# Scratch tile of the post-mix norm where the last scan chunk overlaps the start of the feed-forward

A Trainium2 kernel in Tile, reviewed for correctness before it was run.

## The reference

~~~python
import math
import jax, jax.numpy as jnp
from jax import lax
import numpy as np
D_MODEL = 1024
BATCH = 1
SEQ = 2048
DEPTH = 1
GRID_W = 64
CTX_LEN = 256
D_MIX = D_MODEL
F_WIDTH = D_MIX // 4
N_FGROUPS = 4
FGROUP_DIM = F_WIDTH // N_FGROUPS
SSD_WIDTH = D_MIX - F_WIDTH
SSD_HEAD_DIM = 64
SSD_HEADS = SSD_WIDTH // SSD_HEAD_DIM
SSD_GROUPS = 4
HEADS_PER_GROUP = SSD_HEADS // SSD_GROUPS
D_STATE = 128
BC_WIDTH = SSD_GROUPS * D_STATE
CONV_DIM = SSD_WIDTH + 2 * BC_WIDTH
D_CONV = 7
CHUNK = 128
XBC_OFF = F_WIDTH + SSD_WIDTH
IN_WIDTH = XBC_OFF + CONV_DIM + 2 * SSD_HEADS
D_FF = -(-8 * D_MODEL // (3 * 256)) * 256
N_MOD = 6
EPS = 1e-6
kernel_name = 'fourier_ssd_hybrid_prefix_block'
def rms_norm(x, g):
    xf = x.astype(jnp.float32)
    y = xf * lax.rsqrt(jnp.mean(xf * xf, axis=-1, keepdims=True) + EPS)
    return (y * g.astype(jnp.float32)).astype(x.dtype)
def modulate(h, shift, scale):
    return h * (1 + scale) + shift
def conv_rows(u, w, bias, rows, row_len):
    b, L, ch = u.shape
    half = D_CONV // 2
    up = jnp.pad(u.reshape(b, rows, row_len, ch), ((0, 0), (0, 0), (half, half), (0, 0)))
    out = bias
    for k in range(D_CONV):
        out = out + up[:, :, k:k + row_len, :] * w[:, k]
    return out.reshape(b, L, ch)
def fourier_mix(u):
    b, L, _ = u.shape
    ug = u.reshape(b, L, N_FGROUPS, FGROUP_DIM).astype(jnp.float32)
    yf = jnp.fft.fft2(ug, axes=(1, 3), norm='ortho').real
    return yf.reshape(b, L, F_WIDTH).astype(u.dtype)
def ssd_scan(xdt, dA, Bm, Cm, h0, with_output):
    b, L = xdt.shape[:2]
    nc = L // CHUNK
    xq = xdt.reshape(b, nc, CHUNK, SSD_GROUPS, HEADS_PER_GROUP, SSD_HEAD_DIM)
    aq = dA.reshape(b, nc, CHUNK, SSD_GROUPS, HEADS_PER_GROUP)
    Bq = Bm.reshape(b, nc, CHUNK, SSD_GROUPS, D_STATE)
    Cq = Cm.reshape(b, nc, CHUNK, SSD_GROUPS, D_STATE)
    a_cs = jnp.cumsum(aq, axis=2)
    a_end = a_cs[:, :, -1]
    st = jnp.einsum('bcsgn,bcsgr,bcsgrp->bcgrpn', Bq, jnp.exp(a_end[:, :, None] - a_cs), xq)
    def step(h, inp):
        s_c, a_c = inp
        return jnp.exp(a_c)[..., None, None] * h + s_c, h
    h_fin, h_in = lax.scan(step, h0, (jnp.moveaxis(st, 1, 0), jnp.moveaxis(a_end, 1, 0)))
    if not with_output:
        return None, h_fin
    h_in = jnp.moveaxis(h_in, 0, 1)
    seg = a_cs[:, :, :, None] - a_cs[:, :, None]
    lower = jnp.tril(jnp.ones((CHUNK, CHUNK), dtype=bool))[:, :, None, None]
    decay = jnp.exp(jnp.where(lower, seg, -jnp.inf))
    scores = jnp.einsum('bcqgn,bcsgn->bcqsg', Cq, Bq)
    y_diag = jnp.einsum('bcqsg,bcqsgr,bcsgrp->bcqgrp', scores, decay, xq)
    y_off = jnp.einsum('bcqgn,bcgrpn,bcqgr->bcqgrp', Cq, h_in, jnp.exp(a_cs))
    return (y_diag + y_off).reshape(b, L, SSD_HEADS, SSD_HEAD_DIM), h_fin
def ssd_direction(xs, Bm, Cm, dt_raw, dt_bias, a_log, h0, with_output):
    b, L, _ = xs.shape
    dt = jax.nn.softplus(dt_raw.astype(jnp.float32) + dt_bias.astype(jnp.float32))
    dA = dt * -jnp.exp(a_log.astype(jnp.float32))
    xdt = xs.reshape(b, L, SSD_HEADS, SSD_HEAD_DIM) * dt[..., None]
    return ssd_scan(xdt, dA, Bm.reshape(b, L, SSD_GROUPS, D_STATE),
                    Cm.reshape(b, L, SSD_GROUPS, D_STATE), h0, with_output)
def ssd_bidir(xs, Bm, Cm, dt_raw, dt_bias, a_log, h0_fwd, h0_bwd, with_output):
    flip = lambda t: jnp.flip(t, axis=1)
    y_f, h_f = ssd_direction(xs, Bm, Cm, dt_raw[..., :SSD_HEADS], dt_bias[0], a_log[0], h0_fwd, with_output)
    y_b, h_b = ssd_direction(flip(xs), flip(Bm), flip(Cm), flip(dt_raw[..., SSD_HEADS:]),
                             dt_bias[1], a_log[1], h0_bwd, with_output)
    y = y_f + flip(y_b) if with_output else None
    return y, h_f, h_b
def mixer_inputs(h, w_in, conv_w, conv_b, rows, row_len, full):
    p = h @ (w_in if full else w_in[:, XBC_OFF:])
    if full:
        u_f, z, rest = p[..., :F_WIDTH], p[..., F_WIDTH:XBC_OFF], p[..., XBC_OFF:]
    else:
        u_f, z, rest = None, None, p
    xbc = jax.nn.silu(conv_rows(rest[..., :CONV_DIM], conv_w, conv_b, rows, row_len))
    dt_raw = rest[..., CONV_DIM:]
    xs = xbc[..., :SSD_WIDTH]
    Bm = xbc[..., SSD_WIDTH:SSD_WIDTH + BC_WIDTH]
    Cm = xbc[..., SSD_WIDTH + BC_WIDTH:]
    return u_f, z, xs, Bm, Cm, dt_raw
def mixer_output(u_f, z, xs, y, d_skip, g_ssd, w_out):
    b, L, _ = xs.shape
    y = y + xs.reshape(b, L, SSD_HEADS, SSD_HEAD_DIM) * d_skip[:, None]
    y = y.reshape(b, L, SSD_WIDTH).astype(xs.dtype)
    y = rms_norm(y * jax.nn.silu(z), g_ssd)
    return jnp.concatenate([fourier_mix(u_f), y], axis=-1) @ w_out
def swiglu(h, w_gate, w_up, w_down):
    return (jax.nn.silu(h @ w_gate) * (h @ w_up)) @ w_down
def setup_inputs(seed: int = 0) -> dict:
    key = jax.random.key(seed)
    ks = jax.random.split(key, 24)
    nrm = lambda k, shape, fan_in: jax.random.normal(k, shape, jnp.float32) * fan_in ** -0.5
    gain = lambda k, n: 1.0 + 0.05 * jax.random.normal(k, (DEPTH, n), jnp.float32)
    dt0 = jnp.exp(jax.random.uniform(ks[10], (DEPTH, 2, SSD_HEADS), jnp.float32)
                  * (math.log(0.1) - math.log(0.001)) + math.log(0.001))
    return {
        'x': jax.random.normal(ks[0], (BATCH, SEQ, D_MODEL), jnp.float32),
        'c': jax.random.normal(ks[1], (BATCH, D_MODEL), jnp.float32),
        'ctx': jax.random.normal(ks[2], (BATCH, CTX_LEN, D_MODEL), jnp.float32),
        'c_ctx': jax.random.normal(ks[3], (D_MODEL,), jnp.float32),
        'w_ada': nrm(ks[4], (DEPTH, D_MODEL, N_MOD * D_MODEL), D_MODEL),
        'b_ada': 0.01 * jax.random.normal(ks[5], (DEPTH, N_MOD * D_MODEL), jnp.float32),
        'g_pre_mix': gain(ks[6], D_MODEL),
        'g_post_mix': gain(ks[7], D_MODEL),
        'g_pre_ffn': gain(ks[8], D_MODEL),
        'g_post_ffn': gain(ks[9], D_MODEL),
        'w_in': nrm(ks[11], (DEPTH, D_MODEL, IN_WIDTH), D_MODEL),
        'conv_w': nrm(ks[12], (DEPTH, CONV_DIM, D_CONV), D_CONV),
        'conv_b': 0.01 * jax.random.normal(ks[13], (DEPTH, CONV_DIM), jnp.float32),
        'dt_bias': dt0 + jnp.log(-jnp.expm1(-dt0)),
        'a_log': jnp.log(jax.random.uniform(ks[14], (DEPTH, 2, SSD_HEADS), jnp.float32, 1.0, 16.0)),
        'd_skip': 1.0 + 0.1 * jax.random.normal(ks[15], (DEPTH, SSD_HEADS), jnp.float32),
        'g_ssd': gain(ks[16], SSD_WIDTH),
        'w_out': nrm(ks[17], (DEPTH, D_MIX, D_MODEL), D_MIX),
        'w_gate': nrm(ks[18], (DEPTH, D_MODEL, D_FF), D_MODEL),
        'w_up': nrm(ks[19], (DEPTH, D_MODEL, D_FF), D_MODEL),
        'w_down': nrm(ks[20], (DEPTH, D_FF, D_MODEL), D_FF),
    }
def reference(x, c, ctx, c_ctx, w_ada, b_ada, g_pre_mix, g_post_mix, g_pre_ffn, g_post_ffn,
              w_in, conv_w, conv_b, dt_bias, a_log, d_skip, g_ssd, w_out, w_gate, w_up, w_down):
    b = x.shape[0]
    rows = x.shape[1] // GRID_W
    ctx_len = ctx.shape[1]
    h0 = jnp.zeros((b, SSD_GROUPS, HEADS_PER_GROUP, SSD_HEAD_DIM, D_STATE), jnp.float32)
    for l in range(DEPTH):
        keep_ctx = l + 1 < DEPTH
        mx = (jax.nn.silu(c) @ w_ada[l] + b_ada[l])[:, None, :]
        sm_x, cm_x, gm_x, sf_x, cf_x, gf_x = jnp.split(mx, N_MOD, axis=-1)
        mc = jax.nn.silu(c_ctx) @ w_ada[l] + b_ada[l]
        sm_c, cm_c, gm_c, sf_c, cf_c, gf_c = jnp.split(mc, N_MOD, axis=-1)
        hc = modulate(rms_norm(ctx, g_pre_mix[l]), sm_c, cm_c)
        uf_c, z_c, xs_c, B_c, C_c, dt_c = mixer_inputs(hc, w_in[l], conv_w[l], conv_b[l], 1, ctx_len, keep_ctx)
        y_c, hf_c, hb_c = ssd_bidir(xs_c, B_c, C_c, dt_c, dt_bias[l], a_log[l], h0, h0, keep_ctx)
        hx = modulate(rms_norm(x, g_pre_mix[l]), sm_x, cm_x)
        uf_x, z_x, xs_x, B_x, C_x, dt_x = mixer_inputs(hx, w_in[l], conv_w[l], conv_b[l], rows, GRID_W, True)
        y_x, _, _ = ssd_bidir(xs_x, B_x, C_x, dt_x, dt_bias[l], a_log[l], hf_c, hb_c, True)
        x = x + gm_x * rms_norm(mixer_output(uf_x, z_x, xs_x, y_x, d_skip[l], g_ssd[l], w_out[l]), g_post_mix[l])
        hx2 = modulate(rms_norm(x, g_pre_ffn[l]), sf_x, cf_x)
        x = x + gf_x * rms_norm(swiglu(hx2, w_gate[l], w_up[l], w_down[l]), g_post_ffn[l])
        if keep_ctx:
            out_c = mixer_output(uf_c, z_c, xs_c, y_c, d_skip[l], g_ssd[l], w_out[l])
            ctx = ctx + gm_c * rms_norm(out_c, g_post_mix[l])
            hc2 = modulate(rms_norm(ctx, g_pre_ffn[l]), sf_c, cf_c)
            ctx = ctx + gf_c * rms_norm(swiglu(hc2, w_gate[l], w_up[l], w_down[l]), g_post_ffn[l])
    return x
_drawn_inputs = setup_inputs
def setup_inputs(seed=0):
    import zlib
    import numpy as np
    out = dict(_drawn_inputs(seed))
    spreads = {}
    factors = {'ctx': 5.439, 'c_ctx': 3.494, 'b_ada': 3.351, 'conv_b': 8.0, 'd_skip': 27.769}
    for name, (base, spread) in spreads.items():
        noise = np.random.default_rng([zlib.crc32(name.encode()), seed]).standard_normal(out[name].shape)
        drawn = base * np.exp(spread * noise) if base else spread * noise
        out[name] = __import__('jax').numpy.asarray(drawn.astype(out[name].dtype))
    for name, factor in factors.items():
        out[name] = (out[name] * factor).astype(out[name].dtype)
    return out
~~~

## The kernel before

This version deadlocked:

~~~text
DeadlockException: Deadlock detected!
Tile xn_9617 (needed by I-9618, InstDMACopy from kernel.py::982) is waiting for a slot of tag 'xt' of pool 'ta' (bufs=2); all of that tag's slots are held by xn_9458, xn_9529.
Tile raw_9371 (needed by I-9372, InstDMACopy from kernel.py::172) is waiting for a slot of tag 'raw' (without tag= or offset=, a tile's tag is its name) of pool 'wp' (bufs=4); all of that tag's slots are held by raw_9083, raw_9144, raw_9242, raw_9269.
Tile slot_9364 (needed by I-9365, InstTensorCopy from kernel.py::113) is waiting for a slot of tag 'q' of pool 'p3' (bufs=3); all of that tag's slots are held by rows_9140, slot_9127, slot_9137.
If the tiles on a line above must be live at the same time, raise bufs= for their tag or give some of them another tag.
  line 1695, in kernel: with tile.TileContext(nc) as tc:
~~~

Parts that the change does not touch are left out, as marked.

~~~python
import heapq
import math
from contextlib import ExitStack
from types import SimpleNamespace
import numpy as np
import concourse.bass as bass
import concourse.tile as tile
from concourse import mybir
from concourse._compat import with_exitstack
F32 = mybir.dt.float32
F32R = mybir.dt.float32r
BF16 = mybir.dt.bfloat16
I32 = mybir.dt.int32
AF = mybir.ActivationFunctionType
ALU = mybir.AluOpType
PSUM = bass.MemoryType.PSUM
DRAM = bass.MemoryType.DRAM
P = 128
D = 1024
KD = D // P
SEQ = 2048
CTX = 256
NCH = SEQ // P
HALF = 1024
ROW = 64
UF0, Z0, X0, B0, C0, DT0 = 0, 256, 1024, 1792, 2304, 2816
XB, BB, CB, ZB = 6, 4, 4, 6
NH = 12
HD = 64
NG = 4
HPG = 3
GW = HPG * HD
DFF = 2816
NF = DFF // P
EPS = 1e-6
# ... lines 36 to 59 left out
class Pace:
# ... lines 61 to 79 left out
    def step(self, chain):
        self.t = chain.t
        wait = next(chain.gen, self)
        chain.done = wait is self
        chain.t = self.t + (0.0 if chain.done else wait or 0.0)
        self.t = self.now
# ... lines 86 to 92 left out
    def drain(self, *chains):
        self.forced += 1
        for chain in chains:
            while not chain.done:
                issued = self.issued
                self.step(chain)
                if self.issued == issued and not chain.done and self.heap:
                    other = heapq.heappop(self.heap)[2]
                    if not other.done:
                        if other is not chain:
                            self.step(other)
                        if not other.done:
# ... lines 105 to 131 left out
def fourier_ssd_block(ctx, tc, a):
    nc = tc.nc
    pace = Pace()
    V, S, G, T = (Paced(e, n, pace) for e, n in
# ... lines 136 to 147 left out
    cp = ctx.enter_context(tc.tile_pool(name="cp", bufs=1))
    sm = ctx.enter_context(tc.tile_pool(name="sm", bufs=1))
    dp = ctx.enter_context(tc.tile_pool(name="dp", bufs=1, space=DRAM))
    pms = ExitStack()
    pm = pms.enter_context(tc.tile_pool(name="pm", bufs=2, space=PSUM))
    ap = ctx.enter_context(tc.tile_pool(name="ap", bufs=2))
    wp = ctx.enter_context(tc.tile_pool(name="wp", bufs=2))
    gs = ExitStack()
    cq = gs.enter_context(tc.tile_pool(name="cq", bufs=1))
    g_ = gs.enter_context(tc.tile_pool(name="g", bufs=2))
    pxs = ExitStack()
    px = pxs.enter_context(tc.tile_pool(name="px", bufs=2, space=PSUM))
    def mm():
        return pm.tile([P, 2, 512], F32, tag="mm", name="mm")
    def pair():
        return px.tile([P, 2, 512], F32, tag="y", name="y", bufs=1)
    def bank():
        return px.tile([P, 512], F32, tag="a", name="a")
    def act(slot, dt=F32R, shape=(P, KD, 512)):
        return ap.tile(list(shape), dt, tag=slot, name="act" + slot)
    def scratch(name, shape):
        return dp.tile(shape, F32, tag=name, name=name)
    def wload(src, shape):
        raw = wp.tile(shape, F32, tag="raw", name="raw", bufs=4)
        dma(raw, src)
        return raw
    def wparts(raw, shape, engine=V, first=None, pool=wp, tags=("hi", "lo")):
        hi = pool.tile(shape, F32R, tag=tags[0], name="hi")
        (first.tensor_copy if first else S.copy)(hi, raw)
        lo = pool.tile(shape, F32R, tag=tags[1], name="lo")
# ... lines 178 to 181 left out
    def rsqrt_steps(ssq, n, scale, out):
        ms = sm.tile([P, n], F32, tag="rq_ms", name="rq_ms", bufs=4)
        V.tensor_scalar(ms, ssq, scale, EPS, ALU.mult, ALU.add)
        yield
        y = sm.tile([P, n], F32, tag="rq_y", name="rq_y", bufs=7)
# ... lines 187 to 199 left out
    ident = cp.tile([P, P], F32, name="ident")
    put(ident, a["k_c"][:, 0:P])
    kc = cq.tile([P, 2 * P + 24 + 256], F32, name="kc")
# ... lines 203 to 205 left out
    ones = cp.tile([P, P], F32, name="ones")
    V.memset(ones, 1.0)
    mhalf = cp.tile([P, 4], F32, name="mhalf")
    V.memset(mhalf, -0.5)
    def load_rows(pool, src, tags=("xt",) * 4):
        xt = []
        for t, rows in enumerate(src):
            xx = pool.tile([P, D], F32, tag=tags[t], name="xt", bufs=4 if tags[t] == "xt" else 2)
# ... lines 214 to 216 left out
    def norm_steps(pool, xt, junk="v"):
        n = len(xt)
        ssq = pool.tile([P, 4], F32, tag="ssq", name="ssq")
        for t in range(n):
            jk = pool.tile([P, D], BF16, tag=junk, name="junk")
            S.activation(jk, xt[t], AF.Square, accum_out=ssq[:, t : t + 1])
            yield
        rs = []
# ... lines 225 to 229 left out
    def modulate_steps(pool, xt, hi, lo, scol, shcol, psum, tags=("v",), share=False, ks=range(KD)):
        n = len(xt)
        w = n * P
        for k in ks:
# ... lines 234 to 236 left out
            v = pool.tile([P, 512], F32, tag=tags[k % len(tags)], name="v")
# ... lines 238 to 247 left out
    crow = g_.tile([16, P], F32, tag="v", name="crow")
# ... lines 249 to 254 left out
    ccol = cp.tile([P, 16], F32, name="ccol")
    V.tensor_copy(ccol, pt[:, 0:16])
    ccol2 = ccol.rearrange("p (j k) -> p k j", j=2)
    vrow = g_.tile([44, P], F32, tag="v", name="vrow")
# ... lines 259 to 262 left out
    aneg = cp.tile([P, 24], F32, name="aneg")
    put(aneg, a["a_log"].rearrange("l d h -> (l d h)").partition_broadcast(P))
    vcol = cp.tile([P, 44], F32, name="vcol")
    gpre, gssd, convb, bcol = vcol[:, 0:8], vcol[:, 8:14], vcol[:, 14:28], vcol[:, 28:44]
    c32 = g_.tile([P, KD, 32], F32, tag="lh", name="c32", bufs=1)
# ... lines 268 to 273 left out
    mcs = cp.tile([P, 2, 16], F32, name="mcs")
# ... lines 275 to 296 left out
    def ada_steps():
        for i in range(4):
            acc = g_.tile([P, D], F32, tag="adacc", name="adacc", bufs=1)
            for kb in range(KD):
                wa = wp.tile([P, D], F32, tag="raw", name="adaw", bufs=4)
                dma(wa, w_ada[kb * P : (kb + 1) * P, (2 + i) * D : (3 + i) * D])
                yield 4.0
                while pace.window is False:
                    yield 0.3
                pace.window = pace.window and False
# ... lines 307 to 312 left out
            br = wp.tile([1, D], F32, tag="raw", name="br", bufs=4)
# ... lines 314 to 320 left out
            if i != 1:
                gr = wp.tile([1, D], F32, tag="raw", name="gr", bufs=4)
# ... lines 323 to 329 left out
    lda = cq.tile([P, NCH, 24], F32, name="lda")
    eacs = cq.tile([P, NCH, 24], F32, name="eacs")
    dtb1 = cq.tile([P, NCH, NH], F32, name="dtb1")
    scs = cq.tile([P, NCH + 2, 24], F32, name="scs")
    hdec = cq.tile([P, NCH + 2, 24], F32, name="hdec")
# ... lines 335 to 347 left out
    def project(w, acts, half=None, beside=None):
        ps = mm()
        for i, act_i in enumerate(acts):
            for k in range(KD):
# ... lines 352 to 354 left out
                if k == 5 and act_i[2] == 512:
                    pace.window = pace.window is not None
                pace.due()
            pace.window = pace.window and False
# ... lines 359 to 361 left out
    def dt_section(acts, sec):
# ... lines 363 to 374 left out
        sb = g_.tile([48, HALF], F32, tag="tok", name="dt_sb")
        S.copy(sb[:, 0 : nch * P], ps[0:48].rearrange("p a b -> p (a b)")[:, 0 : nch * P])
        dtp = g_.tile([P, 6, 192], F32, tag="dtp", name="dtp", bufs=1)
# ... lines 378 to 427 left out
        if sec < 2:
# ... lines 429 to 435 left out
            at = g_.tile([96, 2, P], F32, tag="v", name="dt_at")
# ... lines 437 to 441 left out
    def conv(ps, n, row, j, res):
        long = n == HALF
        u = g_.tile([P, n], F32, tag="u" if long else "l_cT", name="u")
        convs.append(u)
        S.copy(u, ps[:, 0:n])
        acc = g_.tile([P, n], F32, tag="acc" if long else "sc", name="acc")
# ... lines 448 to 451 left out
        for k in (2, 4, 1, 5, 0, 6):
            off = k - 3
            w = row - abs(off)
            o, i = max(0, -off), max(0, off)
            while convs[0] is not u:
                yield 0.1
            V.scalar_tensor_tensor(ar[:, :, o : o + w], ur[:, :, i : i + w], convw[:, j, k : k + 1],
# ... lines 459 to 464 left out
    def to_tokens(acc, n, dst, j):
        nt = n // P
        st = g_.tile([P, HALF], F32, tag="tok", name="tok")[:, 0:n]
# ... lines 468 to 475 left out
    def column_block(kind, j, sec, ps):
# ... lines 477 to 490 left out
        elif kind == "z":
            sz = g_.tile([P, HALF], F32, tag="tok", name="sz")
# ... lines 493 to 495 left out
        elif kind == "u":
            uf = g_.tile([P, HALF], F32, tag="tok", name="uf")
# ... lines 498 to 504 left out
    def weighted(ci, d, xt):
        xd = g_.tile([P, NH * HD], F32, tag="xd", name="xd", bufs=1)
        G.tensor_tensor(heads(xd), heads(xt), hb(scs[:, ci, d * NH : (d + 1) * NH]), op=ALU.mult)
        return xd
    def chunk_state(ci, d, xd, bt, h_prev, h, ahead=None):
        es = slice(d * NH, (d + 1) * NH)
        if h_prev is not None:
            G.tensor_tensor(heads(h), heads(h_prev), hb(hdec[:, ci, es]), op=ALU.mult)
        yield
        for hh in range(2):
# ... lines 515 to 519 left out
            hv = h[:, hh * 2 * GW : (hh + 1) * 2 * GW]
            if h_prev is None:
                V.tensor_copy(hv, ps[:, 0 : 2 * GW])
            else:
# ... lines 524 to 528 left out
    def new_h():
        return g_.tile([P, NH * HD], F32, tag="h", name="h")
    hstate = {"f": None, "b": None}
    hbfin_d = scratch("hbfin", [P, NH * HD])
    def load_tok(c):
        sec, i = (2, c - NCH) if c >= NCH else divmod(c, 8)
        xt = g_.tile([P, NH * HD], F32, tag="l_x", name="l_x")
        dma(xt, xtok_d[sec][i])
        bt = g_.tile([P, BB * P], F32, tag="l_b", name="l_b")
        dma(bt, btok_d[sec][i])
        return xt, bt
    def scan_steps(sec):
        if sec == 2:
# ... lines 542 to 548 left out
            h = g_.tile([P, NH * HD], F32, tag="dtp", name="hc", bufs=1)
# ... lines 550 to 568 left out
    def spare():
        yield
        while not (pace.hurry or pace.forced) and pace.busy["DVE"] > pace.now + 1.2:
            yield 0.1
    def butterfly(dst, src, pool):
        s = pool[:, 0:2, :]
        d = pool[:, 2:4, :]
        G.tensor_tensor(d, src[:, 0:2, :], src[:, 2:4, :], op=ALU.subtract)
        V.tensor_tensor(s, src[:, 0:2, :], src[:, 2:4, :], op=ALU.add)
# ... lines 578 to 586 left out
    def fourier_steps():
        tt = act("B", F32, (P, 4, 4, 256))
        wk = act("B", F32, (P, 4, 4, 256))
        for fb in range(2):
# ... lines 591 to 619 left out
            for p in range(4):
                kf = g_.tile([P, 4, 2, P], F32, tag="xt", name="kf", bufs=4)
                dma(kf, a["k_f"][:, p])
                gg = g_.tile([P, 4, 256], F32, tag="xt", name="gg", bufs=4)
# ... lines 624 to 660 left out
    PAIRS = ((3, 2), (1, 0))
    NJ = NF // 2
    GATE_UP = (w_gate, w_up)
    TOGETHER = ((0, 0), (0, NJ - 1), (1, 0))
# ... lines 665 to 685 left out
    def weight_block(j, m, i):
# ... lines 687 to 692 left out
        if i == 1:
            s1, s2 = (ta[0].tile([P, 4, P], F32, tag="ws", name="ws", bufs=4) for _ in range(2))
# ... lines 695 to 699 left out
        if i == 2:
            s = ta[0].tile([P, 4, P], F32, tag="ws", name="ws", bufs=4)
# ... lines 702 to 705 left out
        return s
    ta = []
    def make(kind, p, j, m, i):
        if kind == "d":
# ... lines 710 to 712 left out
        w = wp.tile([P, 2, 4, P], F32R, tag=("hi", "lo")[pos[1] % 2], name="wa")
# ... lines 714 to 718 left out
    ORDER = ((1, 2, 6, 7, 4, 5, 3), (1, 6, 7, 4, 5, 3, 2))
    PIECE = {1: 0, 2: 1, 4: 2, 5: 3, 6: 4, 7: 5, 3: 6}
    SHARE = (("A", (11, 0), (11, 1)), ("A", (21, 0), (21, 1)), ("q", (11, 2), (22, 2)), ("B", (21, 2), (12, 2)),
# ... lines 722 to 725 left out
    def qslot(shape, dt=F32):
        return ff.p3.tile(list(shape), dt, tag="q", name="slot")
# ... lines 728 to 738 left out
    def hidden_loads(ahead):
        while hpos[0] < min(hpos[1] + ahead + 1, 14 * ((NJ + 1) // 2)):
# ... lines 741 to 743 left out
            raw = wp.tile([P, 2, 512], F32, tag="raw", name="hraw", bufs=4)
# ... lines 745 to 747 left out
    def down_parts(p, i, f):
# ... lines 749 to 752 left out
        def temp():
            return ta[0].tile([P, 512], F32, tag="ws", name="wt", bufs=4)
# ... lines 755 to 770 left out
        w = wp.tile([P, 2, 512], F32R, tag=("hi", "lo")[pos[1] % 2], name="wd")
# ... lines 772 to 775 left out
        h = ta[0].tile([P, 2, 512], F32R, tag=tag, name="hd", bufs=bufs)
# ... lines 777 to 788 left out
    mcol = cp.tile([P, 16], F32, name="mcol")
    wo_hi, wo_lo, hs = [], [], {}
    ordered = {mybir.EngineType.PE, mybir.EngineType.DVE, mybir.EngineType.Activation, mybir.EngineType.Pool}
    def chunk_loads(c, fourier=True):
# ... lines 793 to 796 left out
        ch.hf = g_.tile([P, NH * HD], F32, tag="lh", name="l_h", bufs=1)
        dma(ch.hf, hin_d[c])
        ch.bT = g_.tile([P, BB, P], F32, tag="v", name="l_bT")
        dma(ch.bT, bT_d[s].rearrange("g n q -> n g q")[:, :, cs])
        ch.cT = g_.tile([P, CB, P], F32, tag="l_cT", name="l_cT")
        dma(ch.cT, cT_d[s].rearrange("g n q -> n g q")[:, :, cs])
        off = g_.tile([P, D], F32, tag="u", name="off")
# ... lines 804 to 811 left out
    def gate_load(ch):
        s, i = divmod(ch.c, 8)
        src = szT_d[s].rearrange("j f q -> f j q")[:, :, i * P : (i + 1) * P]
        ch.sz = g_.tile([P, ZB, P], F32, tag="tok", name="l_sz")
# ... lines 816 to 820 left out
    def decay_loads(ch):
# ... lines 822 to 824 left out
        for g in range(NG):
            ab = g_.tile([P, 2, HPG, P], F32, tag="xt", name="ab", bufs=4)
# ... lines 827 to 829 left out
    def fourier_split(ch):
        ch.yh = wp.tile([P, KD, P], F32R, tag="hi", name="yh")
        ch.yl = wp.tile([P, KD, P], F32R, tag="lo", name="yl")
# ... lines 833 to 840 left out
    def scores(ch):
# ... lines 842 to 845 left out
        ch.sc = g_.tile([P, NG, P], F32, tag="sc", name="sc")
        S.copy(ch.sc.rearrange("p g q -> p (g q)"), ps)
        dg = g_.tile([P, NG, P], F32, tag="v", name="dg")
        ch.ds = g_.tile([P, NG], F32, tag="ds", name="ds")
# ... lines 850 to 852 left out
    def state_terms(ch):
        ch.offb = g_.tile([P, NH * HD], F32, tag="adacc", name="offb", bufs=1)
# ... lines 855 to 865 left out
        ps = pair()
        for hh in range(2):
            products(ps[:, hh, :], ch.h, hh)
        V.tensor_tensor(ch.offb.rearrange("p (a h e) -> p a h e", a=2, e=HD),
                        ps[:, :, 0 : 2 * GW].rearrange("p a (h e) -> p a h e", e=HD),
                        eacs[:, ch.c, NH:].rearrange("p (a h) -> p a h", a=2).unsqueeze(3).to_broadcast([P, 2, 6, HD]),
                        op=ALU.mult)
        yield
        if ch.c > 0:
            for hh in range(2):
                ps = bank()
                for gg in range(2):
                    g = 2 * hh + gg
                    T.matmul(ps[:, gg * GW : (gg + 1) * GW], ch.bt[:, g * P : (g + 1) * P],
                             ch.xd[:, g * GW : (g + 1) * GW], start=True, stop=True)
                hv = hs["b"][:, hh * 2 * GW : (hh + 1) * 2 * GW]
                V.tensor_tensor(hv, hv, ps[:, 0 : 2 * GW], op=ALU.add)
                yield
    def skip_terms(ch):
        dq = g_.tile([P, NH], F32, tag="dq", name="dq")
        V.tensor_tensor(dq.rearrange("p (g r) -> p g r", r=HPG), dtb1[:, ch.c, :].rearrange("p (g r) -> p g r", r=HPG),
                        ch.ds.unsqueeze(2).to_broadcast([P, NG, HPG]), op=ALU.mult)
        V.tensor_tensor(dq, dq, dsk, op=ALU.add)
        yield
        xq = g_.tile([P, NH * HD], F32, tag="xd", name="xq", bufs=1)
        G.tensor_tensor(heads(xq), heads(ch.xt), hb(dq), op=ALU.mult)
        yield
        V.tensor_tensor(ch.offb, ch.offb, xq, op=ALU.add)
        yield
    def decay_shift(ch, g):
        for d in range(2):
            for r in range(HPG):
                e = d * NH + g * HPG + r
                S.activation(ch.ab[g][:, d, r, :], ch.ab[g][:, d, r, :], AF.Identity, bias=lda[:, ch.c, e : e + 1])
    def decay_pick(ch, g):
        w = ch.ab[g][:, 1]
        V.copy_predicated(w, tri[0].bitcast(I32).unsqueeze(1).to_broadcast([P, HPG, P]), ch.ab[g][:, 0])
        S.activation(w, w, AF.Exp)
    def decay_scores(ch, g):
        w = ch.ab[g][:, 1]
        V.tensor_tensor(w, w, ch.sc[:, g, :].unsqueeze(1).to_broadcast([P, HPG, P]), op=ALU.mult)
    def weights(ch):
        decay_shift(ch, 0)
        yield
        for g in range(NG):
            if g + 1 < NG:
                decay_shift(ch, g + 1)
            decay_pick(ch, g)
            yield
            if g > 0:
                decay_scores(ch, g - 1)
                yield
        decay_scores(ch, NG - 1)
        yield
    def outputs_mm(ch):
        ch.yT = pair().rearrange("p a b -> p (a b)")
        for o in (ch.off, ch.offb):
            for j in range(XB):
                T.matmul(ch.yT[:, j * P : (j + 1) * P], o[:, j * P : (j + 1) * P], ident,
                         start=o is ch.off and j % 4 == 0, stop=False, is_transpose=True)
        for h in range(NH):
            T.matmul(ch.yT[(h % 2) * HD : (h % 2 + 1) * HD, (h // 2) * P : (h // 2 + 1) * P],
                     ch.xt[:, h * HD : (h + 1) * HD], ch.ab[h // HPG][:, 1, h % HPG, :],
                     start=False, stop=h in (6, 7, NH - 2, NH - 1))
    def gate(ch):
        ch.yg = g_.tile([P, ZB, P], F32, tag="acc", name="yg")
        V.tensor_tensor(ch.yg.rearrange("p j q -> p (j q)"), ch.yT[:, 0 : ZB * P],
                        ch.sz.rearrange("p j q -> p (j q)"), op=ALU.mult)
        S.copy(ch.yh[:, 2:, :], ch.yg)
    def gate_split(ch):
        V.tensor_tensor(ch.yl[:, 2:, :], ch.yg, ch.yh[:, 2:, :].bitcast(F32), op=ALU.subtract)
        ch.sq = ch.off.rearrange("p (j q) -> p j q", j=ZB)
        S.activation(ch.sq, ch.yg, AF.Square)
    def square_sums(ch):
        sq = ch.sq
        V.tensor_tensor(sq[:, 0:3], sq[:, 0:3], sq[:, 3:6], op=ALU.add)
        V.tensor_tensor(sq[:, 0], sq[:, 0], sq[:, 1], op=ALU.add)
        V.tensor_tensor(sq[:, 0], sq[:, 0], sq[:, 2], op=ALU.add)
    def out_mm(ps, ch, ks, n, of=None):
        of = of or ks
        for k in ks:
            for j, (a_, w_) in enumerate(((ch.yh, wo_hi[n]), (ch.yl, wo_hi[n]), (ch.yh, wo_lo[n]))):
                T.matmul(ps[:, n, :], a_[:, k, :], w_[:, k, :], start=k == of[0] and j == 0,
                         stop=k == of[-1] and j == 2)
    def fourier_mm(ch):
        ch.pf = mm()
        for n in range(2):
            out_mm(ch.pf, ch, (0, 1), n)
    def fourier_out(ch):
        if ch.c > 0:
            ch.o = wp.tile([P, D], F32, tag="raw", name="o", bufs=4)
        S.copy(ch.o, ch.pf.rearrange("p a b -> p (a b)"))
    def group_norm(ch):
        ps = bank()
        T.matmul(ps[:, 0:1], ch.sq[:, 0], ones[:, 0:1], start=True, stop=True)
        ch.r1 = []
        return rsqrt_steps(ps[:, 0:1], 1, 1.0 / (NH * HD), ch.r1)
    def mix_out(ch, pool=g_, tag="v"):
        V.scalar_tensor_tensor(ch.o, ch.py.rearrange("p a b -> p (a b)"), ch.r1[0], ch.o, ALU.mult, ALU.add)
        jk = pool.tile([P, D], BF16, tag=tag, name="jk", bufs=2 if pool is g_ else 4)
        sq = sm.tile([P, 1], F32, tag="sq1", name="sq1", bufs=2)
        S.activation(jk, ch.o, AF.Square, accum_out=sq)
        ch.r2 = []
        return rsqrt_steps(sq, 1, 1.0 / D, ch.r2)
    def mix_scale(ch):
        V.scalar_tensor_tensor(ch.o, ch.o, ch.r2[0], hs["gmix"], ALU.mult, ALU.mult)
    def residual_load(ch):
        if ch.c > 0:
            ch.xr = wp.tile([P, D], F32, tag="raw", name="xr", bufs=4) if ch.c > 2 else g_.tile([P, D], F32, tag="acc", name="xr")
        dma(ch.xr, x_d[ch.c * P : (ch.c + 1) * P, :])
    def residual(ch, engine):
        engine.tensor_tensor(ch.xr, ch.xr, ch.o, op=ALU.add)
        dma(x2_d[ch.c], ch.xr)
    def tile_norm(t, pair, xf, pool, tag, bufs):
        r, q = divmod(t, 4)
        xn = pool.tile([P, D], F32, tag=tag, name="xn", bufs=bufs)
        dma(xn, x2_d[4 * pair[r] + 3 - q])
        sq = sm.tile([P, 1], F32, tag="sq2", name="sq2", bufs=2)
        jk = xf[r][:, :, (3 - q) * P : (4 - q) * P]
        yield
        S.activation(jk, xn.rearrange("p (k q) -> p k q", k=KD), AF.Square, accum_out=sq)
        yield
        rs = rsqrt_cols(sq, 1, 1.0 / D)
        yield
        V.tensor_scalar(xn, xn, rs, None, ALU.mult)
        normed[t] = xn
    def tile_modulate(t, xn, xf, psum, n):
        r, q = divmod(t, 4)
        out = xf[r][:, :, (3 - q) * P : (4 - q) * P]
        for kk in range(0, KD, n):
            ps = psum()
            for k in range(n):
                T.transpose(ps[:, k * P : (k + 1) * P], xn[:, (kk + k) * P : (kk + k + 1) * P], ident)
            yield
            for k in range(n):
                S.activation(out[:, kk + k, :], ps[:, k * P : (k + 1) * P], AF.Identity,
                             bias=mcol[:, kk + k : kk + k + 1], scale=mcol[:, 8 + kk + k : 9 + kk + k])
    normed, third = {}, []
    def third_sum(xf, t):
        if t > 3:
            x = xf[1][:, :, (7 - t) * P : (8 - t) * P]
            V.tensor_tensor(x[:, 0:4], x[:, 4:8], x[:, 0:4], op=ALU.subtract)
    def norms():
        for t in sorted(prep):
            steps(prep[t], 1)
    EARLY = 4
    TILE_AT = (13, 12, 10, 9, 7, 6, 4, 3)
    prep = {}
    last_sz = []
    def chunk_front(ch):
        state_prep(ch)
        yield 2.0
        steps(scores(ch))
        yield
        yield from state_terms(ch)
        yield
        yield from skip_terms(ch)
    def chunk_step(c, ch, nx, pv):
        if nx:
            state_prep(nx)
        outputs_mm(ch)
        if nx:
            decay_loads(nx)
            gate_load(nx)
        r2 = mix_out(pv) if pv else idle
        w = st = sk = score = idle
        if nx:
            score = scores(nx)
            next(score)
            w, st, sk = weights(nx), state_terms(nx), skip_terms(nx)
        gate(ch)
        steps(score)
        gate_split(ch)
        steps(r2)
        if third:
            third_sum(xf, third.pop())
        fourier_mm(ch)
        steps(wo_rest.pop() if wo_rest else idle)
        steps(w, 1)
        steps(st, 2)
        steps(sk, 1)
        norms()
        fourier_out(ch)
        steps(st, 1)
        steps(w, 1)
        if pv:
            mix_scale(pv)
            residual(pv, G)
        steps(st, 1)
        steps(w, 1)
        steps(st)
        steps(sk, 1)
        square_sums(ch)
        steps(w, 2)
        ch.py = mm()
        out_mm(ch.py, ch, range(2, KD), 0)
        md = idle
# ... lines 1063 to 1084 left out
        out_mm(ch.py, ch, range(2 + EARLY, KD), 1, range(2, KD))
    def last_step(ch, pv):
        outputs_mm(ch)
        gate(ch)
        gate_split(ch)
        r2 = mix_out(pv)
        square_sums(ch)
        steps(r2)
        mix_scale(pv)
        residual(pv, V)
        if third:
            third_sum(xf, third.pop())
# ... lines 1097 to 1102 left out
    def wo_load(n, kp):
        raw = wp.tile([P, 2, 512], F32, tag="raw", name="wo", bufs=4)
# ... lines 1105 to 1124 left out
    def post_mix_rows():
        hs["gmix"] = g_.tile([P, D], F32, tag="dtp", name="gmix", bufs=1)
        dma(hs["gmix"], mods_d[0].rearrange("a d -> (a d)").partition_broadcast(P))
        mr = g_.tile([16, P], F32, tag="v", name="mr")
# ... lines 1129 to 1145 left out
    with tc.manual_schedule(engines=ordered):
        mrow = g_.tile([P, 256], F32, tag="l_b", name="mrow")
# ... lines 1148 to 1156 left out
        wide = [g_.tile([P, 2, 512], F32, tag=tag, name="xT", bufs=1) for tag in ("dtp", "adacc")]
        xT = [w[:, i, :] for w in wide for i in range(2)]
        xT += [g_.tile([P, 512], F32, tag=tag, name="xT", bufs=bufs) for tag, bufs in (("xd", 1), ("h", 2), ("h", 2), ("l_x", 2))]
# ... lines 1160 to 1175 left out
        dtraw = g_.tile([P, KD, 24], F32, tag="l_x", name="dtraw")
        dma(dtraw, w_in[:, :, DT0 : DT0 + 24])
        dma(kc, a["k_c"][:, P:])
        convw = cq.tile([P, 14, 7], F32, name="convw")
        dma(convw, a["conv_w"].rearrange("l (j p) k -> p (l j) k", p=P))
        dtb = cq.tile([P, 24], F32, name="dtb")
        dma(dtb, a["dt_bias"].rearrange("l d h -> (l d h)").partition_broadcast(P))
        dsk = cq.tile([P, NH], F32, name="dsk")
        want(6)
        dma(dsk, a["d_skip"].rearrange("l h -> (l h)").partition_broadcast(P))
        def modulate0(k):
            v = g_.tile([P, 512], F32, tag=("v", "l_cT")[k % 2], name="v")
# ... lines 1188 to 1192 left out
        for bi in first:
            for k in range(4):
# ... lines 1195 to 1197 left out
                if q in (3, 5):
                    steps(split(q // 2 + 1, (V, G)[q // 4], pool=g_, tags=("u", "acc")))
                if q > 11:
                    modulate0(q - 8)
# ... lines 1202 to 1204 left out
                if q == 7:
                    mrow = g_.tile([P, 256], F32, tag="l_b", name="mrow")
# ... lines 1207 to 1214 left out
        w48 = g_.tile([P, KD, 48], F32R, tag="lh", name="w48", bufs=1)
# ... lines 1216 to 1223 left out
        def gates(bi, i):
            sz = g_.tile([P, 512], F32, tag="l_b", name="sz")
# ... lines 1226 to 1359 left out
        xf = [act("A", F32) for _ in range(2)]
        ch, pv = pend[0], None
        gate_load(ch)
        nx = chunk_loads(NCH - 2)
        ff = SimpleNamespace()
        def feed_forward(ch, r1):
            gs.close()
            ff.p3 = ctx.enter_context(tc.tile_pool(name="p3", bufs=3, reuse_waits="tile"))
            ta.append(ctx.enter_context(tc.tile_pool(name="ta", bufs=2, reuse_waits="tile")))
# ... lines 1369 to 1373 left out
            rows = ff.p3.tile([P, 4, D], F32, tag="q", name="rows")
# ... lines 1375 to 1381 left out
        def slot(i):
            tag = "qBBCqqC"[i]
            if tag == "q":
                return ff.p3.tile([P, 2, 4, 512], F32R, tag="q", name="slot")
            return act(tag, F32R, (P, 2, 4, 512))
        def mbank(tag):
            return ff.pac.tile([P, 512], F32, tag=tag, name="m" + tag, bufs=1)
# ... lines 1389 to 1408 left out
        def gate_up(p, blocks, step, last):
            late = idle
            for j in range(NJ):
# ... lines 1412 to 1418 left out
                for m, i in sequence(p, j):
# ... lines 1420 to 1428 left out
                    if i in (3, 4) and m == 0 and sg is None:
                        sg = [ta[0].tile([P, 2, 512], F32, tag="sg", name="sg", bufs=3) for _ in range(2)]
                    if i == 0:
                        s.u2 = ta[0].tile([P, 512], F32, tag="u", name="u2", bufs=4)
                        S.copy(s.u2, ps)
                    elif i in (1, 2):
                        if i == 1:
                            V.tensor_tensor(s.u2, s.u2, ps, op=ALU.add)
                        if 1 in s.b and 2 in s.b:
                            s.u3 = ta[0].tile([P, 512], F32, tag="u", name="u3", bufs=4)
                            V.tensor_tensor(s.u3, s.u2, s.b[2], op=ALU.add)
                    else:
                        part = {4: (0, 0), 6: (0, 1), 5: (1, 0), 3: (1, 1)}[i]
                        out = sg[part[0]][:, part[1]] if sg else None
                        if i == 4:
                            if m == 0:
                                S.activation(out, ps, AF.Silu)
                            else:
                                V.tensor_tensor(out, out, ps, op=ALU.mult)
                        else:
                            u = s.u3 if i == 3 else s.u2
                            if m == 0:
                                V.tensor_tensor(out, u, ps, op=ALU.add)
                                S.activation(out, out, AF.Silu)
                            else:
                                if together:
                                    c = s.u3 if i == 6 else u
                                else:
                                    c = u if i != 5 else ta[0].tile([P, 512], F32, tag="u", name="c", bufs=4)
                                V.tensor_tensor(c, u, ps, op=ALU.add)
                                (V if together or i == 6 else G).tensor_tensor(out, out, c, op=ALU.mult)
                    if j == NJ - 1 and m == 1:
                        last(i)
                    if (m, i) == (0, 2):
                        steps(late)
                    step()
                    yield
                late = hidden(p, j, sg, j == NJ - 1)
                next(late)
            steps(late)
        def hidden(p, j, sg, last):
            (a11, a21), (a12, a22) = ((sg[r][:, 0], sg[r][:, 1]) for r in range(2))
            s = ta[0].tile([P, 4, 512], F32, tag="hs", name="hs", bufs=1)
            e = V if last else G
            e.tensor_tensor(s[:, 0], a21, a22, op=ALU.add)
            e.tensor_tensor(s[:, 1], s[:, 0], a11, op=ALU.subtract)
            G.tensor_tensor(s[:, 2], a11, a21, op=ALU.subtract)
            G.tensor_tensor(s[:, 3], a12, s[:, 1], op=ALU.subtract)
            yield 1
            out = hgate_d[p][j // 2][:, j % 2]
            dma(out[:, 1:3], sg[1])
            dma(out[:, 0], a11)
            dma(out[:, 3:7], s)
        for c in range(NCH - 1, 0, -1):
            chunk_step(c, ch, nx, pv)
            if c == 1:
                quad_load()
                quad_load()
            pv, ch, nx = ch, nx, chunk_loads(c - 2) if c > 1 else None
        last_step(ch, pv)
        pv = ch
        pxs.close()
        pas = ExitStack()
        ff.pac = pas.enter_context(tc.tile_pool(name="pac", bufs=1, space=PSUM, reuse_waits="tile"))
        xs0 = ff.x
        def prepare():
            for t in range(8):
                for _ in tile_norm(t, PAIRS[1], xf1, ta[0], "xt", 2):
                    yield
                yield
                for _ in tile_modulate(t, normed.pop(t), xf1, lambda: mbank("t"), 4):
                    pass
                yield
                third_sum(xf1, t)
        pre = [idle]
        def beside(n=2):
            steps(pre[0], n)
        def last0(i):
            xs1.sum(i)
            xs1.parts(i)
        def last1(i):
            if i == 0:
                hidden_loads(1)
            if i in (2, 4):
                down_load(0, (11, 21)[i // 4], 2)
        run = gate_up(0, xs0, beside, last0)
        steps(run, 1)
        xs0.parts(2)
        steps(run, 1)
        xs0.sum(1)
        steps(run, 2)
        xs0.parts(1)
        xs0.sum(3)
        steps(run, 1)
        xs0.parts(3)
        steps(run, 2)
        xs0.parts(6)
        steps(run, 1)
        xs0.sum(5)
        steps(run, 1)
        xs0.parts(5)
        steps(run, 1)
        r2 = mix_out(pv, ta[0], "u")
        steps(run, 1)
        steps(r2)
        steps(run, 1)
        mix_scale(pv)
        residual(pv, V)
    xf1 = [act("A", F32) for _ in range(2)]
    xs1 = Blocks(xf1)
    pre[0] = prepare()
    steps(run, 999)
    xs_step = [0]
    def early(n=2):
        xs_step[0] += n == 2
        if xs_step[0] in (85, 95, 105, 115):
            down_load(0, *((11, 0), (11, 1), (21, 0), (21, 1))[(xs_step[0] - 85) // 10])
    steps(gate_up(1, xs1, early, last1), 999)
    pas.close()
    pms.close()
    pb = ctx.enter_context(tc.tile_pool(name="pb", bufs=8, space=PSUM, reuse_waits="tile"))
    gffn = [ta[0].tile([P, 512], F32, tag="u", name="gffn", bufs=4) for _ in range(2)]
    for n in range(2):
        dma(gffn[n], mods_d[3][:, n * 512 : (n + 1) * 512].rearrange("a d -> (a d)").partition_broadcast(P))
    half = [slice(0, 512), slice(512, D)]
    def squares(src, sq, t, n):
        jk = ta[0].tile([P, 512], BF16, tag="u", name="jk", bufs=4)
        S.activation(jk, src, AF.Square, accum_out=sq[:, t, n : n + 1])
    def rows_load(p, r):
        ff.x2 = act("C", F32, (P, 4, D))
        b = PAIRS[p][r]
        for t in range(4):
            dma(ff.x2[:, t], x2_d[4 * b + t])
    def finish(p, r, o, sq):
        ss = ta[0].tile([P, 4], F32, tag="fss", name="fss", bufs=2)
        V.tensor_tensor(ss, sq[:, :, 0], sq[:, :, 1], op=ALU.add)
        rs = []
        for _ in rsqrt_steps(ss, 4, 1.0 / D, rs):
            yield
        for t in range(4):
            for n in range(2):
                oh = o[:, t, half[n]]
                V.scalar_tensor_tensor(oh, oh, rs[0][:, t : t + 1], gffn[n], ALU.mult, ALU.mult)
                G.tensor_tensor(oh, oh, ff.x2[:, t, half[n]], op=ALU.add)
                yield
        b = PAIRS[p][r]
        dma(out_d[4 * b * P : 4 * (b + 1) * P, :].rearrange("(t p) d -> p t d", p=P), o)
    def finish_last(p, o, sq, acc):
        b = PAIRS[p][0]
        for t in range(4):
            sq1 = ta[0].tile([P, 1], F32, tag="fsq1", name="fsq1", bufs=4)
            jk = ta[0].tile([P, 512], BF16, tag="u", name="jk", bufs=4)
            S.activation(jk, acc[t], AF.Square, accum_out=sq1)
            ss = ta[0].tile([P, 1], F32, tag="fss1", name="fss1", bufs=4)
            V.tensor_tensor(ss, sq[:, t, 1:2], sq1, op=ALU.add)
            rq = []
            run = rsqrt_steps(ss, 1, 1.0 / D, rq)
            steps(run, 1)
            y = wp.tile([P, D], F32, tag="raw", name="y", bufs=4)
            V.tensor_tensor(y[:, half[0]], acc[t], gffn[0], op=ALU.mult)
            steps(run)
            rows = out_d[(4 * b + t) * P : (4 * b + t + 1) * P, :]
            for n in (1, 0):
                yh, oh, x2 = y[:, half[n]], (o[:, t, half[1]] if n else y[:, half[0]]), ff.x2[:, t, half[n]]
                if t < 2 or (t == 2 and n):
                    S.activation(yh, oh, AF.Copy, scale=rq[0])
                    G.tensor_tensor(yh, yh, x2, op=ALU.add)
                else:
                    V.scalar_tensor_tensor(yh, oh, rq[0], x2, ALU.mult, ALU.add)
                if t > 1:
                    dma(rows[:, half[n]], yh)
            if t < 2:
                dma(rows, y)
    def schedule(p):
        at = {}
        if p == 0:
            at = {(0, 2): (0, 12, 0), (0, 5): (0, 12, 1), (0, 8): (0, 22, 0), (1, 1): (0, 22, 1), (1, 4): (0, 12, 2), (1, 7): (0, 22, 2),
                  (4, 2): (1, 11, 0), (4, 6): (1, 11, 1), (5, 2): (1, 12, 0), (5, 6): (1, 12, 1), (5, 9): (1, 11, 2),
                  (6, 0): (1, 12, 2), (6, 3): (1, 22, 0), (6, 7): (1, 22, 1)}
            rows = {(5, 4): 1, (6, 10): 0}
        else:
            at = {(0, 3): (1, 22, 2), (1, 0): (1, 21, 2), (1, 3): (1, 21, 0), (1, 6): (1, 21, 1)}
            rows = {(4, 4): 1, (6, 2): 0}
        return at, rows
    def down(p, prev):
        at, rows = schedule(p)
        order = ORDER[p]
        run = prev
        for pos_, i in enumerate(order):
            begin, keep = i in (1, 6, 7, 5), i in (2, 4, 3)
            if begin:
                banks = [pb.tile([P, 512], F32, tag="b", name="b") for _ in range(4)]
                if i == 1:
                    first = banks
            acc = first if i == 2 else banks
            end = p == 1 and pos_ == 6
            tail = 4 if end else 2
            f = 0
            while f < NJ:
                m = tail if f == NJ - tail else 1
# ... lines 1629 to 1643 left out
            if i == 1:
                ff.o1 = qslot((P, 4, D))
                sq1, sq2 = (ta[0].tile([P, 4, 2], F32, tag="fsq", name="fsq", bufs=3) for _ in range(2))
# ... lines 1647 to 1681 left out
_INS = ["x", "c", "ctx", "c_ctx", "w_ada", "b_ada", "g_pre_mix", "g_post_mix", "g_pre_ffn", "g_post_ffn", "w_in",
        "conv_w", "conv_b", "dt_bias", "a_log", "d_skip", "g_ssd", "w_out", "w_gate", "w_up", "w_down"]
def kernel(**inputs):
# ... lines 1685 to 1689 left out
    for name in _INS + list(consts):
        arr = np.ascontiguousarray(consts[name] if name in consts else inputs[name])
        arrays[f"in_{name}_dram"] = arr
        args[name] = nc.dram_tensor(f"in_{name}_dram", arr.shape, mybir.dt.from_np(arr.dtype), kind="ExternalInput").ap()
    args["out"] = nc.dram_tensor("out_0_dram", (1, SEQ, D), F32, kind="ExternalOutput").ap()
# ... lines 1695 to 1699 left out
~~~

## The change

The last chunk's mix output is normalised while the first gate/up blocks of the feed-forward already run. The junk output of its sum-of-squares activation used the `u` tag of pool `ta`, whose four slots also carry the `u2`/`u3` partial sums. The change passes the buffer count in as a parameter and puts that junk tile in the `xt` tag, which is idle until `prepare()` begins. This should let the last chunk finish, release its tiles and clear the deadlock.

~~~diff
--- before.py
+++ after.py
@@ -959,11 +959,11 @@
         ps = bank()
         T.matmul(ps[:, 0:1], ch.sq[:, 0], ones[:, 0:1], start=True, stop=True)
         ch.r1 = []
         return rsqrt_steps(ps[:, 0:1], 1, 1.0 / (NH * HD), ch.r1)
-    def mix_out(ch, pool=g_, tag="v"):
+    def mix_out(ch, pool=g_, tag="v", bufs=2):
         V.scalar_tensor_tensor(ch.o, ch.py.rearrange("p a b -> p (a b)"), ch.r1[0], ch.o, ALU.mult, ALU.add)
-        jk = pool.tile([P, D], BF16, tag=tag, name="jk", bufs=2 if pool is g_ else 4)
+        jk = pool.tile([P, D], BF16, tag=tag, name="jk", bufs=bufs)
         sq = sm.tile([P, 1], F32, tag="sq1", name="sq1", bufs=2)
         S.activation(jk, ch.o, AF.Square, accum_out=sq)
         ch.r2 = []
         return rsqrt_steps(sq, 1, 1.0 / D, ch.r2)
@@ -1527,9 +1527,9 @@
         xs0.sum(5)
         steps(run, 1)
         xs0.parts(5)
         steps(run, 1)
-        r2 = mix_out(pv, ta[0], "u")
+        r2 = mix_out(pv, ta[0], "xt", 2)
         steps(run, 1)
         steps(r2)
         steps(run, 1)
         mix_scale(pv)
~~~

## The check

The check is the build for the chip, then a run in the instruction-level simulator with its race detector on. The run must end, and the outputs must be finite and agree with the reference within bounds. The ways it can end:

A. it passes
B. a data race: two accesses to the same memory (SBUF, PSUM or DRAM) that nothing orders, a PSUM bank conflict among them
C. a semaphore race: a wait that different increments can meet, or an increment or clear that is not ordered with a wait and can change what the wait sees
D. deadlock or hang: instructions wait on each other for ever, whether the build finds the cycle, the simulator stops, or the run times out
E. NaN or inf turns up in an output or on the way
F. wrong values: finite, but they differ from the reference by more than the check allows
G. a read of memory that was never written or still holds another tile's data, or an access out of bounds
H. the build refuses the kernel: no space, an operand or instruction that the hardware rules do not allow, or a check of the builder such as low-precision accumulation
I. the chip stops the program with an error

## The review, before the run

The arithmetic is the same as before, so the question is whether this change breaks the reported cycle.

**Which wait is the root.** Three tiles were stuck.
- `xn_9617` is the third `xn` of `prepare()`. Its holders `xn_9458` and `xn_9529` still have readers that have not run.
- `raw_9371` is a weight load. Its holders wait for weight splits on ordered engines.
- `slot_9364` is written by a tensor copy, I-9365, and needs tag `q` of `p3` (bufs=3). This is the only compute instruction listed.

**Who holds `q`.** `tag = "qBBCqqC"[i]` gives `q` to pieces 0, 4 and 5. The ids 9127 and 9137, just before `rows_9140`, fit pieces 0 and 4 made in `feed_forward`. Both are needed through the whole pass. The third slot is `rows`, `[P, 4, D]`.

From 9140 to 9364 there are about 224 ids. That matches nine `run` steps of roughly twelve matmuls plus weight and evacuation work. So `slot_9364` is `xs0.parts(5)`, called after step 9.

**When `rows` is released.** For `ch.c == 0`, neither `fourier_out` nor `residual_load` allocates `ch.o` or `ch.xr`. `hs["gmix"]` lived in `g_`, which `gs.close()` has ended. The feed-forward setup must therefore supply all three, and `rows` is the evident home, although those lines are hidden.

Its last accesses are then `mix_out(pv, ...)`, `mix_scale(pv)` and `residual(pv, V)` with its store. In program order these come after steps 10, 10–12 and 12. All of them follow `xs0.parts(5)`.

**The cycle.** `manual_schedule(engines=ordered)` keeps PE, DVE, Activation and Pool in code order.
- If I-9365 is on DVE, the `V.scalar_tensor_tensor` of `mix_out` is behind it in the same queue. `rows` can never be released.
- If it is on Pool, DVE could reach `residual` only if nothing in steps 10–12 needs later Pool work or piece 5. The old build shows that something did block.

Neither path involves the junk tile.

**Was `u` ever the blocker?** With both matrices taken together, the live `u` tiles are two `u2` and two `u3`, exactly four. By the likely piece order 0, 4, 2, 1, 3, 6, 5, `u3` of m=0 is last read at step 9. The junk tile at step 10 can then take its slot. A junk write whose only missing resource was a `u` slot should also appear in the report, and no line names `u`. Either Activation had not reached it, or it had already passed. In both cases moving it frees nothing that I-9365 needs.

**New use of `xt`.** The junk tile is first in code order and the `xn` loads follow it, so two slots suffice. `[P, D]` BF16 takes 2 KB per partition and fits in the 4 KB slot. The old preloading of two `xn` tiles is only delayed. No new cycle arises here.

**Other checks.**
- `mix_out` calls with the default `g_` still get `bufs=2`, tag `v`, as before.
- `sq` in `sm` keeps its two buffers, and `ch.r1`/`ch.r2` are unchanged.
- The junk data is never read, so its type and place cannot change values.
- PSUM holders such as `ch.py` are untouched, and no PSUM tag was in the report.
- `prepare()` starts after `residual`, so the order of the `x2_d[0]` store and load is unchanged.
- Semaphores come from Tile, and the change adds no manual waits.

**Least trusted place.** `xs0.parts(5)` sits ahead of `mix_out`/`mix_scale`/`residual` while `rows` still owns the third `q` slot. A cure would move `parts(5)` after `residual`, or give `rows` another slot. The remaining doubt is the hidden code of `Blocks.parts` and `feed_forward`.

Chances: A 13%, B 1%, C 1%, D 81%, E 0.5%, F 1%, G 1%, H 1%, I 0.5%.

Forecast: D.

## The result

The version deadlocked.

~~~text
DeadlockException: Deadlock detected!
Tile raw_9371 (needed by I-9372, InstDMACopy from kernel.py::172) is waiting for a slot of tag 'raw' (without tag= or offset=, a tile's tag is its name) of pool 'wp' (bufs=4); all of that tag's slots are held by raw_9083, raw_9144, raw_9242, raw_9269.
Tile slot_9364 (needed by I-9365, InstTensorCopy from kernel.py::113) is waiting for a slot of tag 'q' of pool 'p3' (bufs=3); all of that tag's slots are held by rows_9140, slot_9127, slot_9137.
If the tiles on a line above must be live at the same time, raise bufs= for their tag or give some of them another tag.
  line 1695, in kernel: with tile.TileContext(nc) as tc:
~~~

## The repair

A later version passed the same check. Against the failing version:

~~~diff
--- before.py
+++ after.py
@@ -1519,27 +1519,24 @@
         steps(run, 2)
         xs0.parts(1)
         xs0.sum(3)
         steps(run, 1)
         xs0.parts(3)
         steps(run, 2)
         xs0.parts(6)
         steps(run, 1)
         xs0.sum(5)
-        steps(run, 1)
-        xs0.parts(5)
-        steps(run, 1)
         r2 = mix_out(pv, ta[0], "xt", 2)
         steps(run, 1)
         steps(r2)
-        steps(run, 1)
         mix_scale(pv)
         residual(pv, V)
+        xs0.parts(5)
     xf1 = [act("A", F32) for _ in range(2)]
     xs1 = Blocks(xf1)
     pre[0] = prepare()
     steps(run, 999)
     xs_step = [0]
     def early(n=2):
         xs_step[0] += n == 2
         if xs_step[0] in (85, 95, 105, 115):
             down_load(0, *((11, 0), (11, 1), (21, 0), (21, 1))[(xs_step[0] - 85) // 10])
~~~

## Which parts matter

Each of these was run through the same check:

- only the part of the repair at lines 1534 to 1537 (from `steps(run, 1)`) of the failing version: deadlocked, as before

## Why

**The fault.** Two tiles need the same slot of tag `q` of pool `p3` (bufs=3), and the later one is written before the earlier one can be finished with. The change edited neither of them.

**The holder, in code order.** `feed_forward` makes `rows = ff.p3.tile([P, 4, D], F32, tag="q", name="rows")`, the `rows_9140` of the message. For chunk 0, `fourier_out` and `residual_load` allocate nothing (`if ch.c > 0`). `gs.close()` has also ended `g_`, the pool in which `gmix` lived. The last chunk's output, residual and gain rows therefore need another home, and `rows` fits. Its last uses are `mix_out`, `mix_scale` and `residual(pv, V)` with its store.

**The waiter, in code order.** `tag = "qBBCqqC"[i]` gives `q` to indices 0, 4 and 5. The calls between `run = gate_up(...)` and `residual` are `parts(2)`, `(1)`, `(3)`, `(6)` and `(5)`. Only index 5 has tag `q`, so `slot_9364` is read as the tile of `xs0.parts(5)`. That call stands after `rows` is made and before `mix_out`.

**The cycle.**
- I-9365, the first write of `slot_9364`, waits for one of `rows_9140`, `slot_9127` and `slot_9137`.
- The two `slot` tiles are numbered just below `rows_9140`. They fit pieces 0 and 4, which the remaining gate/up products still need.
- `rows` is freed only after `residual`, which comes later in the code.
- `manual_schedule(engines=ordered)` keeps PE, DVE, Activation and Pool in code order. If I-9365 is on DVE, `mix_out`'s `V.scalar_tensor_tensor` stands behind it. If it is on Activation, `mix_out`'s `S.activation` on `ch.o` stands behind it. The message does not name the engine.

**The other line.** `raw_9371` is a later weight load than its four holders. It is best read as a consequence: the readers that free those holders would then stand on blocked queues, though that code is left out. The repair touches no `raw` line, and the later version passes.

The `xn` line of the earlier report has gone. That fits the junk tile now coming first in tag `xt`: its write is stuck, so the `xn` loads wait their turn behind it. The cycle itself stayed.

**The repair.** It deletes `xs0.parts(5)` ahead of `mix_out` and calls it after `residual(pv, V)`. `rows` then has all its uses in front of the write that takes its slot. This cures the order and does not merely silence the check.

The run of a part agrees. The deletion of the step before `mix_scale` plus the added late call, with the early call left in place, deadlocked as before. The cure therefore needs the first group of deleted lines, and of these the early `parts(5)` is the one that fits the message.

**The deleted steps.** `steps(run, …)` before `parts(5)` adds up to 9 in the failing version (1+1+2+1+2+1+1). It is also 9 in the repaired one (8, then 1 after `mix_out`). Steps 10 to 12 now come under `steps(run, 999)`, behind `parts(5)`. Which pieces those three steps read depends on the left-out `sequence`, so it is not shown that they had to follow `parts(5)`; by the review's likely piece order they would read pieces 3 and 6. Whether moving only the call, with the steps kept in front of it, would fail was not run.

**Not settled.** It is not shown whether the `xt` junk tile is needed once the order is right, because the repaired version with tag `u` was not run. The exact use of each row of `rows` follows from the code around it and from the repair, not from a message.

## On a chip

The build stops, so no program reached a chip. By the code, the same order of waits would hang there: the Trainium skill's PSUM page calls the ScalarE and VectorE queues strict FIFO, and its page on debugging hangs names an unsatisfiable set of waits as a usual cause of a hang. No run on a chip shows it.

## The review in hindsight

The review was right in letter and in cause. The deciding step was to ask who holds the third `q` slot and when it is freed: "All of them follow `xs0.parts(5)`." It reached the late uses of `rows` from the `if ch.c > 0` conditions and from `gs.close()`. It also saw that the junk tile's tag lies on neither path of the cycle.

It tested the alternative properly as well. A junk write that lacked only a `u` slot would have been a line of the report, and no line named `u`.

Two points are weaker. The match by number, "about 224 ids" for nine steps, rests on an estimate of the work per step. The tag string settles it better: of the `xs0.parts` calls after `rows`, only index 5 has tag `q`.

The proposed cure, "move `parts(5)` after `residual`", also says nothing of the three `steps(run, 1)` that would then stand in front of it. The step count shows that the repair keeps `parts(5)` between the ninth and the tenth step. Whether the shorter cure would have worked was not run.

## What to carry to other kernels

When a change answers a slot deadlock, take each waiting tile and its holders, place the holder's last use in code order, and see whether it comes after the waiter's first write on engines kept in code order. A change that relieves a tag which no line of the report names should be distrusted: here one line went away and the cycle stayed. If the cure is to move an allocation later, move the holder's last uses in front of it and count that the consumers of the new tile still come behind it. Adding the call at the new place while the old call remained did not help.
